# A change to a kernel

A Trainium2 kernel in raw Bass. Each change is traced through the code before it is run; then its result is given, and at the end why.

## The inputs

From the reference program:

~~~python
D_MODEL = 1024
BATCH = 1
SEQ = 256
DEPTH = 2
CHUNK = 64
HG_HEADS = 4
HG_DK = 128
HG_W = HG_HEADS * HG_DK
RET_HEADS = 4
RET_DK = 128
RET_DV = 256
RET_QK = RET_HEADS * RET_DK
RET_V = RET_HEADS * RET_DV
ML_HEADS = 4
ML_DK = 128
ML_DV = 256
ML_QK = ML_HEADS * ML_DK
ML_V = ML_HEADS * ML_DV
CONV_W = 4
D_FF = 4 * D_MODEL
EPS = 1e-6
GATE_CAP = 15.0
ROPE_BASE = 10000.0
N_EVEN = (DEPTH + 1) // 2
N_ODD = DEPTH // 2
EVEN_IN = 4 * HG_W + 2 * RET_QK + 2 * RET_V
EVEN_OUT = HG_W + RET_V
ODD_IN = 2 * ML_QK + 2 * ML_V + 2 * ML_HEADS
DEPTH_2 = 1
DN_HEADS = 4
DN_HEAD_DIM = 128
DN_WIDTH = DN_HEADS * DN_HEAD_DIM
DN_CONV = 4
DN_CHUNK = 64
MB_HEADS = 8
MB_HEAD_DIM = 64
MB_WIDTH = MB_HEADS * MB_HEAD_DIM
MB_BLOCK = 256
MB_TOPK = 3
MB_QCHUNK = 32
N_BRANCH = 2
IN_COLS = 4 * DN_WIDTH + 2 * DN_HEADS + 4 * MB_WIDTH + N_BRANCH * D_MODEL
NORM_EPS = 1e-6
_drawn_inputs = setup_inputs
def setup_inputs(seed=0):
    out = dict(first_inputs(seed))
    for name, value in second_inputs(seed + 1).items():
        if name != "x":
            out[name + "_2"] = value
    return out
def setup_inputs(seed=0):
    import zlib
    import numpy as np
    out = dict(_drawn_inputs(seed))
    spreads = {}
    factors = {'hg_lower_bound': 2.918,
     'od_conv_b': 7.428,
     'g_pre_2': 8.0,
     'g_post_2': 8.0,
     'a_log_2': 5.963,
     'dn_norm_g_2': 8.0}
    for name, (base, spread) in spreads.items():
        noise = np.random.default_rng([zlib.crc32(name.encode()), seed]).standard_normal(out[name].shape)
        drawn = base * np.exp(spread * noise) if base else spread * noise
        out[name] = jnp.asarray(drawn.astype(out[name].dtype))
    for name, factor in factors.items():
        out[name] = (out[name] * factor).astype(out[name].dtype)
    return out
~~~

## The kernel

This version passes the check below. Parts that the changes do not touch are left out, as marked.

~~~python
from contextlib import ExitStack
import numpy as np
import concourse.bass as bass
import concourse.mybir as mybir
from concourse.alu_op_type import AluOpType as ALU
F32 = mybir.dt.float32
F32R = mybir.dt.float32r
BF16 = mybir.dt.bfloat16
ACT = mybir.ActivationFunctionType
AX = mybir.AxisListType.X
P = 128
T = 256
TT = T // P
D = 1024
DC = D // P
EPS = 1e-6
H = 4
LEVELS = [1, 2, 4, 8, 16, 32, 64]
CHUNK = 64
# ... lines 20 to 23 left out
def plan_tiles():
# ... lines 25 to 31 left out
    def rows(name, w, r0, n):
# ... lines 33 to 72 left out
TILES = plan_tiles()
FIRST = {}
LAST = {}
# ... lines 76 to 78 left out
    LAST[_t[0]] = _n + 1
# ... lines 80 to 92 left out
def plan_lin():
    g = ["*n0a", "*n0b", "hf", "hq", "hi", "rq", "rk", "rv0", "rv1", "hg", "rg0", "rg1", "*y0a", "*y0b", "*y0c"]
    def mlp(l):
        out = [f"n{l}c0", f"n{l}c1"]
        for i in range(8):
# ... lines 98 to 100 left out
                out.append(f"*up{l}_0")
            if ada_summed(l, i):
# ... lines 103 to 111 stand in the diff
_LIN = plan_lin()
LIN = {name.lstrip("*"): n for n, name in enumerate(_LIN)}
SPECIAL = {name[1:]: n for n, name in enumerate([g for g in _LIN if g[0] == "*"])}
# ... lines 115 to 120 left out
def constants():
    f = np.float32
    s, t = np.arange(P)[:, None], np.arange(P)[None, :]
    ident = np.eye(P, dtype=f)
    ones = np.ones((P, P), f)
    causal = np.concatenate([(s <= t), np.ones((P, P)), (s <= t)], 1).astype(f)
    below = np.where(t <= s, 0.0, NEG)
    block = np.concatenate([below, np.zeros((P, P)), below], 1).astype(f)
    reset = np.broadcast_to(np.arange(T) % CHUNK != 0, (P, T)).astype(f)
    table = {"ident": ident, "ones": ones, "causal": causal, "block": block, "reset": reset}
    dk = 128
# ... lines 132 to 137 left out
    even = {"decay": np.concatenate(decay, 1), "cos": np.concatenate([np.tile(cos, (2, 2))], 1),
            "sin": np.concatenate([np.tile(-sin, (1, 2)), np.tile(sin, (1, 2))], 0)}
    return table, {k: v.astype(f) for k, v in even.items()}
def offsets(table):
    at, out = 0, {}
# ... lines 143 to 146 left out
_C, _CE = constants()
C_AT, C_W = offsets(_C)
# ... lines 149 to 155 stand in the diff
    COL[_k] = _at
    _at += _w
NCOL = _at
ROWS = ["n0post", "n0mpost", "n1post", "n1mpost", "bgate", "gpost"]
O_AT = dict(q=0, k=1024, v=2048, og=4096, w=6144, pt=7680, rows=9216, junk=13568, pre=15616, y=0)
S_AT = dict(k=0, q=1024, v=2048, bq=3072, qg=4096, vb=5120, D=6144, at=7168, X=8192, Y=9216, Pm=10240, am=11264,
            qk=13312, z=14336, rows=15360,
            pre=10240,
# ... lines 164 to 166 left out
            ydn=11264, s=8192, pt=11264, ymb=7168, mix=4096, sig_gm0=8192, sig_gm1=9216)
ARENA = 17920
# ... lines 169 to 174 stand in the diff
        def sb(name, shape, dt=F32):
            return ctx.enter_context(nc.sbuf_tensor(name, shape, dt))
        def sem(name):
            return ctx.enter_context(nc.semaphore(name))
# ... lines 179 to 183 left out
        h_hi = sb("h_hi", [P, 12, T], F32R)
        h_lo = sb("h_lo", [P, 12, T], F32R)
# ... lines 186 to 189 left out
        colbuf = sb("colbuf", [P, NCOL])
        cst = sb("cst", [P, C_W])
# ... lines 192 to 206 stand in the diff
            a, b = CE_AT[name]
            return arena[:, E_AT["even"] + a:E_AT["even"] + b]
# ... lines 209 to 218 left out
        lin_special = sem("lin_special")
        lin_free = [sem(f"lin_free{i}") for i in range(2)]
        act_step = sem("act_step")
        dve_step = sem("dve_step")
# ... lines 223 to 235 left out
        z_out = sem("z_out")
        r_done = sem("r_done")
        rd_ready = sem("rd_ready")
# ... lines 239 to 248 stand in the diff
        conv_ready = sem("conv_ready")
        taps_ready = sem("taps_ready")
# ... lines 251 to 256 left out
        erow_ready = sem("erow_ready")
# ... lines 258 to 265 left out
        cols_done = sem("cols_done")
        cols_read = sem("cols_read")
# ... lines 268 to 296 left out
            def after(s, n=1):
                seen[s.name] = seen.get(s.name, 0) + n
                eng.wait_ge(s, seen[s.name])
            return after
        def filled(eng, name):
            if name in SPECIAL:
                eng.wait_ge(lin_special, SPECIAL[name] + 1)
            else:
                eng.wait_ge(tile_used, ORDINAL[LAST[name]])
        def pair(name):
            return lin[LIN[name] % 2]
        def freed(name):
            return lin_free[LIN[name] % 2]
        def read_out(eng, name):
            eng.wait_ge(freed(name), LIN[name] // 2 + 1)
# ... lines 312 to 367 left out
        def _(pe):
            after = counter(pe)
            late = []
            def open_pair(name):
                g = LIN[name]
                if g >= 2:
                    pe.wait_ge(lin_free[g % 2], g // 2)
# ... lines 375 to 377 left out
            def passes(dst, st_hi, st_lo, mv_hi, mv_lo, first, last):
                pe.matmul(dst, st_hi, mv_hi, start=first, stop=False)
                pe.matmul(dst, st_hi, mv_lo, start=False, stop=False)
                return pe.matmul(dst, st_lo, mv_hi, start=False, stop=last)
# ... lines 382 to 392 left out
            def project_token_major(name, halves=(0, 1), token_tiles=(0, 1)):
                if 0 in halves:
                    open_pair(name)
                for i in halves:
                    hi, lo = split_tile(FIRST[name] + i)
                    for t in token_tiles:
                        for k in range(4):
                            h = [part[:, t * P:(t + 1) * P] for part in chunk(4 * i + k)]
                            mm = passes(pair(name)[:, t * 512:(t + 1) * 512], *h,
                                        hi[:, k * 512:(k + 1) * 512], lo[:, k * 512:(k + 1) * 512],
                                        i == 0 and k == 0, i == 1 and k == 3)
                    if 1 in token_tiles:
                        mm.then_inc(tile_used, 1)
# ... lines 406 to 519 left out
            def chunk(k):
                for first, name in list(late):
                    if first <= k < first + 4:
                        read_out(pe, name)
                        late.remove((first, name))
                return h_hi[:, k, :], h_lo[:, k, :]
# ... lines 526 to 625 left out
            def first_turned(names, done):
                return lambda b: turned(0, b, names, done)
# ... lines 628 to 642 stand in the diff
                        mm = pe.transpose(acc[:, at:at + H], row(w, base)[:, t * P:(t + 1) * P], ident[0:H, 0:H])
                mm.then_inc(cols_done, 1)
            def to_all_partitions(name, w, t0=0, n=T, base=O_AT["rows"]):
                open_pair(name)
                for h in range(H):
                    sel = ident[0:H, h:h + 1].to_broadcast([H, P])
# ... lines 649 to 665 stand in the diff
                k, q = (arena[:, O_AT[n] + h * T:O_AT[n] + (h + 1) * T] for n in "kq")
                pe.matmul(acc[:, h * 512:h * 512 + T], k[:, 0:P], q, start=True, stop=True)
# ... lines 668 to 681 left out
            mm.then_inc(lin_special, 1)
# ... lines 683 to 693 left out
            def at(name, n=P, off=0):
                return arena[:, S_AT[name] + off:S_AT[name] + off + n]
            def srow(i):
                return row(i, S_AT["rows"])
            def fill(name, half):
                (project_feature_major if name in ("dk", "dq", "dv", "bq", "bk") else project_token_major)(name, (half,))
            def sum_squares(src):
# ... lines 701 to 703 left out
                mm.then_inc(cols_done, 1)
            def inverse_lengths(name):
                open_pair(name)
                after(diag_ready)
                for i in range(8):
# ... lines 709 to 719 stand in the diff
            fill("dv", 0)
            after(cols_read)
            sum_squares("sqq")
            fill("dv", 1)
# ... lines 724 to 730 stand in the diff
            after(l2_done, 2)
            for i in range(8):
                k = at("k", P, i * P)
# ... lines 734 to 736 left out
            def head_transposes(name, src):
                open_pair(name)
                for t in range(TT):
                    for h in range(H):
                        i = t * H + h
                        mm = pe.transpose(pair(name)[:, i * P:(i + 1) * P], at(src, P, h * T + t * P), ident)
                mm.then_inc(lin_special, 1)
            head_transposes("dkt", "k")
            fill("bq", 0)
            to_all_partitions("deg", 3, P, P, base=S_AT["rows"])
            fill("bq", 1)
            after(silu_ready, 3)
            head_transposes("dvt", "v")
            fillers = [(n, i) for n in ("bk", "bv", "bz", "gd0") for i in range(2)]
# ... lines 751 to 872 left out
        def _(act):
# ... lines 874 to 876 left out
            def link(ins):
                steps[0] += 1
                ins.then_inc(act_step, 1)
                act.wait_ge(act_step, steps[0])
            def split_until(n):
                for j in range(split_next[0], min(n, n_tiles)):
                    if is_ada(j):
                        continue
                    o = ORDINAL[j]
                    act.wait_ge(loaded[j % RAW], 16 * (j // RAW + 1))
                    if o >= SPLIT:
                        act.wait_ge(tile_used, o - SPLIT + 1)
                    act.copy(w_hi[:, o % SPLIT, :], raw[:, j % RAW, :]).then_inc(hi_done, 1)
                split_next[0] = max(split_next[0], min(n, n_tiles))
            def ahead(name):
                split_until(past(name, 3))
# ... lines 893 to 911 left out
            def boundary(name, names, gain, bias=None):
# ... lines 913 to 922 left out
                def h_part(t, b):
                    after(xt_done)
                    for k in range(4 * b, 4 * b + 4):
                        ins = act.activation(h_hi[:, k, t * P:(t + 1) * P], pair(names[t])[:, k * P:(k + 1) * P], ACT.Identity,
                                             scale=gain(k), bias=0.0 if bias is None else bias(k))
# ... lines 928 to 957 left out
            def lead_out(name, t, func, scaled=True):
# ... lines 959 to 965 left out
                act.activation(arena[:, z:z + 512], acc[:, t * 512:(t + 1) * 512], func,
                               scale=r_of(t) if scaled else 1.0).then_inc(z_out, 1)
# ... lines 968 to 972 left out
            def to_h(names, gain, bias=None, dst=h_hi, first=0):
                for i, name in enumerate(names):
                    filled(act, name)
                    for c in range(4):
                        k = first + 4 * i + c
                        ins = act.activation(dst[:, k, :], pair(name)[:, c * T:(c + 1) * T], ACT.Identity,
                                             scale=gain(k), bias=0.0 if bias is None else bias(k))
# ... lines 980 to 988 left out
            def mlp(l):
# ... lines 990 to 994 left out
                for i in range(8):
# ... lines 996 to 999 left out
                    if i == 0:
                        filled(act, name)
                        act.copy(r, pair(name)[:, :]).then_inc(freed(name), 1)
# ... lines 1003 to 1016 left out
            split_until(1)
# ... lines 1018 to 1029 stand in the diff
            filled(act, "hf")
            act.activation(ev("Z0"), pair("hf")[:, :], ACT.Sigmoid).then_inc(freed("hf"), 1)
            ahead("hq")
            filled(act, "hq")
            act.activation(ev("qs"), pair("hq")[:, :], ACT.Silu).then_inc(freed("hq"), 1)
# ... lines 1035 to 1038 left out
            act.copy(ev("vhg"), pair("hi")[:, :]).then_inc(freed("hi"), 1)
            def level_exp():
                after(diff_ready)
                act.activation(ev("D"), ev("D"), ACT.Exp).then_inc(decay_ready, 1)
            def swap_halves(name):
# ... lines 1044 to 1048 left out
                act.copy(arena[64:128, E_AT["ghg"]:E_AT["ghg"] + 1024], pair(name)[0:64, :]).then_inc(swap_ready, 1)
            def copy_out(name, dst, func=ACT.Copy):
                ahead(name)
                filled(act, name)
                act.activation(dst.rearrange("p (t c) -> p t c", t=TT) if len(dst.shape) == 2 else dst,
                               pair(name)[:, :].rearrange("p (t c) -> p t c", t=TT), func).then_inc(freed(name), 1)
# ... lines 1055 to 1088 left out
            def row(i, base=O_AT["rows"]):
                return arena[0:H, base + i * T:base + (i + 1) * T]
            def conv_silu(dst, bias=None):
                after(conv_ready)
                silu(dst, bias)
# ... lines 1094 to 1098 left out
            def odd_half(name, j):
                return arena[:, O_AT[name]:O_AT[name] + 2048].rearrange("p (t c) -> p t c", t=TT)[:, :, j * 512:(j + 1) * 512]
            def scaled_out(name, dst, func=ACT.Copy):
                ahead(name)
                filled(act, name)
                for t in range(TT):
                    ins = act.activation(dst[:, t, :], pair(name)[:, t * 512:(t + 1) * 512], func, scale=r_of(t))
                ins.then_inc(freed(name), 1)
            split_until(past("mq", 2))
            lead_out("mq", 0, ACT.Copy)
# ... lines 1109 to 1133 stand in the diff
            head_squares(256, O_AT["junk"])
            split_until(LAST["mo1"] + 2)
# ... lines 1136 to 1143 left out
            def at(name, n=1024, off=0):
                return arena[:, S_AT[name] + off:S_AT[name] + off + n]
            def srow(i):
                return row(i, S_AT["rows"])
            def root_lengths():
                after(ms_ready)
                act.activation(stat[:, 32:40], stat[:, 16:24], ACT.Sqrt).then_inc(sd_ready, 1)
# ... lines 1151 to 1176 stand in the diff
            split_until(LAST["dz"] + 4)
            copy_out("dv", at("pre", 1024, 2048))
            filled(act, "dbeta")
            act.copy(at("beta"), pair("dbeta")[:, :]).then_inc(freed("dbeta"), 1)
# ... lines 1181 to 1186 left out
            act.activation(at("D"), at("D"), ACT.Exp).then_inc(w_exp_ready, 1)
            split_until(LAST["dv"] + 4)
# ... lines 1189 to 1195 stand in the diff
            ins.then_inc(freed("dvt"), 1)
            split_until(LAST["bq"] + 4)
            after(p_done)
            act.copy(at("X"), acc[:, 0:1024]).then_inc(inv_ready, 1)
            evac = {2: "bk", 4: "bv", 6: "bz"}
            for l in range(2, 8):
                split_until(LAST["bq"] + 3 + l)
                after(p_done)
                act.copy(at("Pm"), acc[:, 0:1024]).then_inc(p_copied, 1)
# ... lines 1205 to 1208 left out
            act.activation(at("wt", 512), acc[:, 512:1024], ACT.Copy, scale=-1.0).then_inc(wt_ready, 1)
            after(s_done)
            act.copy(at("S", 512), acc[:, 1024:1536]).then_inc(wt_ready, 1)
# ... lines 1212 to 1237 left out
        def _(dve):
# ... lines 1239 to 1241 left out
            def link(ins):
                steps[0] += 1
                ins.then_inc(dve_step, 1)
                dve.wait_ge(dve_step, steps[0])
            def split_until(n):
                for j in range(split_next[0], min(n, n_tiles)):
                    r = raw[:, j % RAW, :]
                    if is_ada(j):
                        i, part = int(TILES[j][0][3:]), TILES[j][4] // 512
# ... lines 1251 to 1270 left out
            def ahead(name):
                split_until(past(name, 3))
# ... lines 1273 to 1324 left out
            def boundary(name, names, gain, bias=None):
                row = rowbuf[:, :]
# ... lines 1327 to 1343 left out
                def h_part(t, b):
# ... lines 1345 to 1348 left out
                    def src(k):
# ... lines 1350 to 1399 left out
            for t in range(TT):
                scales_in(t)
# ... lines 1402 to 1417 stand in the diff
            for r in range(3):
                ins = dve.tensor_tensor(stat[:, 60 + 4 * r:64 + 4 * r], hl[:, r, :], stat[:, 84:88], ALU.subtract)
# ... lines 1420 to 1427 left out
            dve.wait_ge(freed("hf"), LIN["hf"] // 2 + 1)
# ... lines 1429 to 1433 left out
            dve.tensor_scalar(ev("k"), ev("Z0"), -1.0, 1.0, ALU.mult, ALU.add).then_inc(z_ready, 1)
# ... lines 1435 to 1441 left out
            def diffs(l):
# ... lines 1443 to 1453 left out
                def end(c):
                    return b[:, :, c, 63:64].to_broadcast([P, H, 64])
# ... lines 1456 to 1475 left out
            def keep(l):
# ... lines 1477 to 1482 left out
                src = acc[:, a:a + 1024].rearrange("p (n t) -> p n t", n=8)
# ... lines 1484 to 1587 left out
            def ada_columns(i):
# ... lines 1589 to 1592 left out
                else:
                    j = 4 * (i - 2)
                    dst = ada_col[:, 8 + j:12 + j]
                    dve.tensor_tensor(dst, p, col("bscale", j, 4), ALU.add).then_inc(freed(f"ada{i}"), 1)
# ... lines 1597 to 1603 left out
            def row(i, base=O_AT["rows"]):
                return arena[0:H, base + i * T:base + (i + 1) * T]
            def conv(name, pre, dst, weight, chunk, taps=4):
                read_out(dve, name)
                for j in reversed(range(taps)):
                    o = taps - 1 - j
                    for b in range(4):
                        src = arena[:, pre + b * T:pre + (b + 1) * T - o]
                        d = arena[:, dst + b * T + o:dst + (b + 1) * T]
                        w = col(weight, (chunk + b) * taps + j)
                        if o == 0:
                            ins = dve.tensor_scalar(d, src, w, None, ALU.mult)
                        else:
                            ins = dve.scalar_tensor_tensor(d, src, w, d, ALU.mult, ALU.add)
# ... lines 1618 to 1668 stand in the diff
                src = pair("mrow")[:, h * T:(h + 1) * T]
                dve.tensor_scalar(w3[:, h, 0:T], src, stat[:, 56 + h:57 + h], 0.0, ALU.subtract, ALU.max)
                ins = dve.tensor_scalar(w3[:, h, T:T + P], src[:, P:T], stat[:, 60 + h:61 + h], 0.0, ALU.subtract, ALU.max)
# ... lines 1672 to 1678 stand in the diff
            after(sc_done)
            pt3 = arena[:, O_AT["pt"]:O_AT["pt"] + 1536].rearrange("p (h t) -> p h t", h=H)
# ... lines 1681 to 1684 left out
            dve.tensor_copy(stat[:, 80:88], pair("mden")[:, 0:8]).then_inc(freed("mden"), 1)
# ... lines 1686 to 1692 left out
            dve.tensor_scalar(stat[:, 16:24], stat[:, 16:24], 1.0 / 256, EPS, ALU.mult, ALU.add).then_inc(ms_ready, 1)
# ... lines 1694 to 1700 left out
            scaled_heads(256, y_odd, (0, 1),
                         lambda t, h: arena[:, O_AT["og"] + t * D + h * 256:O_AT["og"] + t * D + (h + 1) * 256]).then_inc(o_used, 1)
# ... lines 1703 to 1707 left out
            dve.tensor_tensor(y_last, y_last, half(arena[:, O_AT["og"]:O_AT["og"] + 2 * D], 1), ALU.mult).then_inc(o_used, 1)
# ... lines 1709 to 1714 left out
            def at(name, n=1024, off=0):
                return arena[:, S_AT[name] + off:S_AT[name] + off + n]
# ... lines 1717 to 1723 stand in the diff
            def lengths(reads):
                after(cols_done)
                dve.tensor_scalar(stat[:, 16:24], acc[:, 0:8], EPS, None, ALU.add).then_inc(cols_read, 1)
                dve.wait_ge(cols_read, reads)
                dve.engine_nop().then_inc(ms_ready, 1)
# ... lines 1729 to 1731 left out
                dve.tensor_tensor(at("dia").rearrange("p (n t) -> p n t", n=8), over_blocks(ident), r8, ALU.mult).then_inc(diag_ready, 1)
            def normalised(name, dst, scale):
                filled(dve, name)
                dve.scalar_tensor_tensor(at(dst), at(dst), scale, pair(name)[:, :], ALU.mult, ALU.mult).then_inc(freed(name), 1)
# ... lines 1736 to 1750 stand in the diff
            dve.tensor_tensor(less[:, :, 0, :], g[:, :, 0, :], end(0), ALU.subtract)
            dve.tensor_copy(less[:, :, 1, :], g[:, :, 1, :])
            dve.tensor_copy(whole[:, :, 0, :], g[:, :, 0, :])
            link(dve.tensor_tensor(whole[:, :, 1, :], g[:, :, 1, :], end(0), ALU.add))
# ... lines 1755 to 1765 stand in the diff
            filled(dve, "drow")
            for h in range(H):
# ... lines 1768 to 1772 left out
            ins.then_inc(freed("drow"), 1)
            read_out(dve, "drow")
            dve.engine_nop().then_inc(w_diff_ready, 1)
# ... lines 1776 to 1780 left out
            ins.then_inc(freed("dkt"), 1)
            read_out(dve, "dkt")
            dve.engine_nop().then_inc(kbg_ready, 1)
# ... lines 1784 to 1786 left out
            dve.tensor_tensor(at("qg", 512).rearrange("p (h t) -> p h t", h=H), q3,
                              pair("deg")[:, 0:512].rearrange("p (h t) -> p h t", h=H), ALU.mult).then_inc(freed("deg"), 1)
# ... lines 1789 to 1792 left out
            link(dve.tensor_tensor(d8, d8, over_blocks(const_of("causal")[:, 0:P]), ALU.mult))
            read_out(dve, "dbeta")
            link(dve.tensor_tensor(at("at"), at("D"), at("beta"), ALU.mult))
            after(sc_done)
            dve.tensor_tensor(at("qk"), at("D"), acc[:, 1024:2048], ALU.mult)
            dve.tensor_tensor(at("at"), at("at"), acc[:, 0:1024], ALU.mult).then_inc(at_ready, 1)
# ... lines 1799 to 1837 left out
            def gated(i, gate):
# ... lines 1839 to 1843 left out
                else:
                    own = acc[:, i * 1024:(i + 1) * 1024].rearrange("p (t c) -> p t c", t=TT)
# ... lines 1846 to 1873 left out
def _host_layout(i):
# ... lines 1875 to 1894 left out
    def put(name, v):
        cols[0:v.shape[0], COL[name]:COL[name] + v.shape[1]] = v
# ... lines 1897 to 1910 left out
    put("bshift", chunks(b[0:D]))
    put("bscale", chunks(b[D:2 * D]))
# ... lines 1913 to 1921 stand in the diff
            "masks": level_masks(), "x_in": np.asarray(i["x"])}
# ... lines 1923 to 1932 left out
~~~

## The check

Each version is built for the chip and then run in the instruction-level simulator with its race detector on. The run must end, and the outputs must be finite and agree with the reference within bounds. A version can fail by a data race, a semaphore race, a deadlock, NaN or inf, wrong values, a read of memory that it has not written, or a refusal by the build. The simulator fills memory that was never written with NaN and refuses most reads of bytes that still belong to an earlier tile.

## Change 1, to the kernel above

~~~diff
--- before.py
+++ after.py
@@ -103,9 +103,9 @@
                 out.append("*" + ada_summed(l, i))
         return out
     g += mlp(0)
-    g += ["n1a0", "n1a1", "*mrowg", "*mq", "mk", "mv0", "mv1", "*mrow", "mo0", "*mden", "mo1", "*y1a", "*y1b"]
+    g += ["n1a0", "n1a1", "*mq", "mk", "mv0", "mv1", "*mrow", "mo0", "*mden", "mo1", "*y1a", "*y1b"]
     g += mlp(1)
-    g += ["n2a0", "n2a1", "*drowg", "*dk", "dq", "dz", "*dkn", "dv", "*dqn", "*dbeta", "*drow", "*dkt", "bq",
+    g += ["n2a0", "n2a1", "*dk", "dq", "dz", "*dkn", "dv", "*dqn", "*dbeta", "*drow", "*dkt", "bq",
           "*deg", "*dvt", "bk", "bv", "bz", "gd0", "*gate", "gd1", "*dyt", "*bt0", "*bt1", "*bt2",
           "gm0", "*by", "gm1", "*byt", "*y2a", "*y2b"]
     return g
@@ -149,7 +149,7 @@
 CE_AT, CE_W = offsets(_CE)
 COLS = [("n0g", 8), ("n0m", 8), ("n1g", 8), ("n1m", 8), ("gpre", 8), ("hlb", 12), ("hgn", 1), ("retn", 2), ("mln", 2),
         ("dnn", 1), ("convw", 32), ("convb", 8), ("convd", 48), ("bshift", 8), ("bscale", 8), ("c", 8),
-        ("wg1", 64), ("wg2", 64), ("gateb", 2), ("alog", 1), ("dtb", 1)]
+        ("wg1", 64), ("wg2", 64), ("gateb", 8), ("alog", 4), ("dtb", 8)]
 COL = {}
 _at = 0
 for _k, _w in COLS:
@@ -169,6 +169,8 @@
 E_AT = dict(qs=0, k=1024, b=2048, D=3072, Z0=4096, Z1=5120, scd=6144, sco=7168, vhg=7680, rq=8704, rk=9728,
             ghg=10752, rv=11776, gret=13824, even=15872, y=0, pt=3072, junk=4608)
 LEAD = dict(xs=8192, bias=4096, z=11264, diag=17408, r=17664)
+GATE = dict(z=0, src=16, mag=24, e=32, q=40, q2=48, sp=56, sum=64, ealog=72)
+GATE_ACC = dict(z=1536, sum=1552, m=1568, row=1664, brow=1024)
 SUMS = ["ev_out", "down0_7", "od_out", "down1_7", "out"]
 def build(nc, weights, cols, rows, const, const_even, masks, x_in, out, stop=None):
     with ExitStack() as ctx:
@@ -192,15 +194,20 @@
         msk = sb("msk", [P, 8 * P], mybir.dt.uint16)
         stat = sb("stat", [P, 160])
         ada_col = sb("ada_col", [P, 16])
+        gat = sb("gat", [P, 80])
         arena = sb("arena", [P, ARENA])
         lin = [ctx.enter_context(nc.psum_tensor(f"lin{i}", [P, 1024], F32)) for i in range(2)]
         acc = ctx.enter_context(nc.psum_tensor("acc", [P, 2048], F32))
-        wg_hi, wg_lo = (h[:, 8:12, :].rearrange("p c t -> p (c t)").rearrange("p (k m) -> p k m", k=DC) for h in (h_hi, h_lo))
+        wg_hi, wg_lo = (h[:, 8, 0:64].rearrange("p (k m) -> p k m", k=DC) for h in (h_hi, h_lo))
         def col(name, i=0, n=1, rows_=P):
             return colbuf[0:rows_, COL[name] + i:COL[name] + i + n]
         def const_of(name, rows_=P):
             return cst[0:rows_, C_AT[name][0]:C_AT[name][1]]
         ident, ones = const_of("ident"), const_of("ones")
+        def gate(name, n=8):
+            return gat[:, GATE[name]:GATE[name] + n]
+        def by_tile(ap):
+            return ap.rearrange("p (t h) -> p t h", t=TT)
         def ev(name, n=1024, off=0):
             return arena[:, E_AT[name] + off:E_AT[name] + off + n]
         def ev_const(name):
@@ -239,10 +246,15 @@
         rb_done = sem("rb_done")
         r_ready = sem("r_ready")
         tanh_done = sem("tanh_done")
-        zero_ready = sem("zero_ready")
+        gates_done = sem("gates_done")
+        z_gate = sem("z_gate")
+        sp_ready = sem("sp_ready")
+        cum_done = sem("cum_done")
+        c_gate = sem("c_gate")
+        crow_done = sem("crow_done")
+        crow_ready = sem("crow_ready")
         wg_hi_ready = sem("wg_hi_ready")
         wg_ready = sem("wg_ready")
-        tanh_ready = sem("tanh_ready")
         abs_ready = sem("abs_ready")
         exp_ready = sem("exp_ready")
         rows_ready = sem("rows_ready")
@@ -628,15 +640,32 @@
             accumulate_rows("ev_out", chunk, True, True, {1: lambda: transposes(["y0b"], y_even, 4), 2: last_heads},
                             first_turned(("n0c0", "n0c1"), 0))
             mlp(0, first_turned(("n1a0", "n1a1"), 1))
-            def gate_rows(name):
-                open_pair(name)
+            def gates():
                 after(wg_ready)
-                for k in range(DC):
-                    mm = passes(pair(name)[:, 0:T], wg_hi[:, k, :], wg_lo[:, k, :], *chunk(k), k == 0, k == DC - 1)
-                mm.then_inc(lin_special, 1)
+                for t in range(TT):
+                    at = GATE_ACC["z"] + 8 * t
+                    for k in range(DC):
+                        h = [part[:, k, t * P:(t + 1) * P] for part in (h_hi, h_lo)]
+                        mm = passes(acc[:, at:at + 8], *h, wg_hi[:, k, :], wg_lo[:, k, :], k == 0, k == DC - 1)
+                mm.then_inc(gates_done, 1)
             def row(i, base=O_AT["rows"]):
                 return arena[0:H, base + i * T:base + (i + 1) * T]
-            def to_columns(which, base=O_AT["rows"]):
+            def gate_sums():
+                after(sp_ready)
+                at = GATE_ACC["sum"]
+                tri = const_of("causal")[:, 0:P]
+                for t in range(TT):
+                    o = acc[:, at + 4 * t:at + 4 * t + 4]
+                    if t == 1:
+                        pe.matmul(o, ones, gate("sp")[:, 0:4], start=True, stop=False)
+                    mm = pe.matmul(o, tri, gate("sp")[:, 4 * t:4 * t + 4], start=t == 0, stop=True)
+                mm.then_inc(cum_done, 1)
+            def turned_columns(at, src):
+                for t in range(TT):
+                    o = at + t * P
+                    mm = pe.transpose(acc[0:H, o:o + P], src[:, 4 * t:4 * t + 4], ident)
+                return mm
+            def to_columns(which, base):
                 for i, w in enumerate(which):
                     for t in range(TT):
                         at = (i * TT + t) * H
@@ -649,17 +678,24 @@
                     mm = pe.matmul(pair(name)[:, h * n:(h + 1) * n], sel, row(w, base)[:, t0:t0 + n], start=True, stop=True)
                 mm.then_inc(lin_special, 1)
             lead("mq", ("n1a0", "n1a1"), 1)
-            gate_rows("mrowg")
+            gates()
             broadcast_r()
             lead_turned("mq")
             project_feature_major("mk")
-            project_token_major("mv0")
+            gate_sums()
+            project_token_major("mv0", (0,))
+            after(c_gate)
+            turned_columns(GATE_ACC["row"], stat[:, 56:64]).then_inc(crow_done, 1)
+            project_token_major("mv0", (1,))
             project_token_major("mv1", (0,))
-            after(rows_ready)
+            after(crow_ready)
+            for t in range(TT):
+                at = GATE_ACC["m"] + t * H
+                mm = pe.transpose(acc[:, at:at + H], row(8)[:, t * P:(t + 1) * P], ident[0:H, 0:H])
+            mm.then_inc(cols_done, 1)
+            to_all_partitions("mrow", 8)
+            project_token_major("mv1", (1,))
             after(r_ready)
-            to_columns((7, 9))
-            project_token_major("mv1", (1,))
-            to_all_partitions("mrow", 8)
             after(silu_ready, 2)
             after(cols_read)
             for h in range(H):
@@ -709,11 +745,14 @@
                     mm = pe.matmul(pair(name)[:, i * P:(i + 1) * P], ones, at("dia", P, i * P), start=True, stop=True)
                 mm.then_inc(lin_special, 1)
             lead("dk", ("n2a0", "n2a1"), 3, True)
-            gate_rows("drowg")
+            gates()
             lead_turned("dk")
             fill("dq", 0)
             fill("dq", 1)
             sum_squares("sqk")
+            after(sp_ready)
+            turned_columns(GATE_ACC["brow"], stat[:, 128:136])
+            turned_columns(GATE_ACC["row"], gate("sum")).then_inc(crow_done, 1)
             fill("dz", 0)
             inverse_lengths("dkn")
             fill("dz", 1)
@@ -724,7 +763,7 @@
             inverse_lengths("dqn")
             after(erow_ready)
             after(cols_read)
-            to_columns((7, 8, 4, 3, 0), S_AT["rows"])
+            to_columns((7, 8, 4, 3), S_AT["rows"])
             to_all_partitions("dbeta", 0, base=S_AT["rows"])
             to_all_partitions("drow", 7, base=S_AT["rows"])
             after(cols_read)
@@ -1018,12 +1057,7 @@
             act.wait_ge(s_small, 32)
             to_h(["n0a", "n0b"], lambda k: col("n0g", k))
             def gate_weights(name):
-                if name == "wg1":
-                    act.wait_ge(zero_ready, 1)
-                w = col(name, 0, 64).rearrange("p (k g h) -> p k g h", g=2, h=H)
-                for g in range(2):
-                    ins = act.copy(wg_hi[:, :, 32 * g:32 * g + H], w[:, :, g, :])
-                ins.then_inc(wg_hi_ready, 1)
+                act.copy(wg_hi, col(name, 0, 64).rearrange("p (k m) -> p k m", k=DC)).then_inc(wg_hi_ready, 1)
             after(diff_ready)
             act.activation(stat[:, 72:84], stat[:, 60:72], ACT.Exp).then_inc(decay_ready, 1)
             ahead("hf")
@@ -1109,25 +1143,27 @@
             lead_out("mq", 1, ACT.Copy)
             ahead("mq")
             all_partitions_out()
-            read_out(act, "mrowg")
-            after(tanh_ready)
-            act.activation(row(0), row(0), ACT.Tanh, scale=1 / 15.0, bias=stat[0:H, 60:61])
-            act.activation(row(1), row(1), ACT.Tanh, scale=1 / 15.0, bias=stat[0:H, 61:62]).then_inc(tanh_done, 1)
+            after(z_gate)
+            act.activation(gate("z", 16), gate("z", 16), ACT.Tanh, scale=1 / 15.0).then_inc(tanh_done, 1)
             copy_out("mq", arena[:, O_AT["pre"]:O_AT["pre"] + 1024])
+            after(abs_ready)
+            act.activation(gate("e"), gate("mag"), ACT.Exp, scale=-1.0).then_inc(exp_ready, 1)
+            split_until(LAST["mq"] + 4)
+            split_until(LAST["mq"] + 5)
             conv_silu(O_AT["q"], ("convb", 0))
             ahead("mk")
-            after(abs_ready)
-            act.activation(row(3), row(2), ACT.Exp, scale=-1.0).then_inc(exp_ready, 1)
             split_until(LAST["mk"] + 4)
+            split_until(LAST["mv0"] + 3)
+            conv_silu(O_AT["k"], ("convb", 4))
             scaled_out("mv0", odd_half("v", 0))
-            conv_silu(O_AT["k"], ("convb", 4))
             split_until(LAST["mv0"] + 4)
             act.wait_ge(cols_read, 1)
             act.activation(stat[:, 72:80], stat[:, 64:72], ACT.Exp).then_inc(exp_ready, 1)
-            scaled_out("mv1", odd_half("v", 1))
+            split_until(LAST["mv1"] + 3)
             after(w_diff_ready)
             w = arena[:, O_AT["w"]:O_AT["w"] + 1536]
             act.activation(w, w, ACT.Exp, scale=-1.0).then_inc(w_exp_ready, 1)
+            scaled_out("mv1", odd_half("v", 1))
             split_until(LAST["mv1"] + 4)
             scaled_out("mo0", odd_half("og", 0), ACT.Sigmoid)
             after(o_done)
@@ -1151,26 +1187,26 @@
             lead_out("dk", 0, ACT.Copy, False)
             ahead("dk")
             lead_out("dk", 1, ACT.Copy, False)
-            filled(act, "drowg")
-            act.activation(srow(0), pair("drowg")[0:H, 0:T], ACT.Sigmoid)
-            act.activation(srow(1), pair("drowg")[32:32 + H, 0:T], ACT.Identity, bias=col("dtb", 0, 1, H)).then_inc(freed("drowg"), 1)
             copy_out("dk", at("pre"))
+            after(z_gate)
+            act.activation(by_tile(stat[:, 128:136]), by_tile(gate("z", 16))[:, :, 0:4], ACT.Sigmoid)
+            act.activation(gate("ealog", 4), col("alog", 0, 4), ACT.Exp)
+            after(abs_ready)
+            act.activation(gate("e"), gate("mag"), ACT.Exp, scale=-1.0).then_inc(exp_ready, 1)
+            split_until(LAST["dk"] + 4)
             conv_silu(S_AT["k"])
             act.wait_ge(silu_ready, 3)
             act.activation(at("sqk"), at("k"), ACT.Square).then_inc(l2_sq, 1)
-            split_until(LAST["dk"] + 4)
+            copy_out("dq", at("pre", 1024, 1024))
             root_lengths()
-            copy_out("dq", at("pre", 1024, 1024))
+            after(crow_done, 2)
+            act.copy(srow(0), acc[0:H, GATE_ACC["brow"]:GATE_ACC["brow"] + T])
             split_until(LAST["dq"] + 4)
             conv_silu(S_AT["q"])
             act.wait_ge(silu_ready, 4)
             act.activation(at("sqq"), at("q"), ACT.Square).then_inc(l2_sq, 1)
-            after(abs_ready)
-            act.activation(stat[0:H, 60:61], col("alog", 0, 1, H), ACT.Exp)
-            act.activation(srow(3), srow(2), ACT.Exp, scale=-1.0).then_inc(exp_ready, 1)
             copy_out("dz", at("z"), ACT.Silu)
-            act.wait_ge(rows_ready, 2)
-            act.wait_ge(exp_ready, 3)
+            act.wait_ge(rows_ready, 1)
             act.activation(srow(3), srow(9), ACT.Exp)
             act.activation(srow(4), srow(2), ACT.Exp).then_inc(erow_ready, 1)
             root_lengths()
@@ -1189,7 +1225,6 @@
             act.wait_ge(v_conv, 3)
             silu(S_AT["v"])
             copy_out("bq", at("bq"))
-            act.wait_ge(cols_read, 4)
             filled(act, "dvt")
             for i in range(8):
                 ins = act.activation(at("vb", P, i * P), pair("dvt")[:, i * P:(i + 1) * P], ACT.Copy, scale=stat[:, 128 + i:129 + i])
@@ -1402,16 +1437,9 @@
             split_until(1)
             to_h(["n0a", "n0b"], lambda k: col("n0g", k))
             def gate_weights(name):
-                if name == "wg1":
-                    eight = ident.rearrange("p (o m) -> p o m", o=1).to_broadcast([P, DC, P])
-                    link(dve.tensor_scalar(wg_lo, eight, 0.0, None, ALU.mult))
-                    dve.tensor_scalar(wg_hi, eight, 0.0, None, ALU.mult).then_inc(zero_ready, 1)
                 after(wg_hi_ready)
-                w = col(name, 0, 64).rearrange("p (k g h) -> p k g h", g=2, h=H)
-                for g in range(2):
-                    own = slice(32 * g, 32 * g + H)
-                    ins = dve.tensor_tensor(wg_lo[:, :, own], w[:, :, g, :], wg_hi[:, :, own].bitcast(F32), ALU.subtract)
-                ins.then_inc(wg_ready, 1)
+                w = col(name, 0, 64).rearrange("p (k m) -> p k m", k=DC)
+                dve.tensor_tensor(wg_lo, w, wg_hi.bitcast(F32), ALU.subtract).then_inc(wg_ready, 1)
             hl = col("hlb", 0, 12).rearrange("p (r h) -> p r h", r=3)
             link(dve.tensor_tensor(stat[:, 84:88], hl[:, 0, :], hl[:, 1, :], ALU.max))
             link(dve.tensor_tensor(stat[:, 84:88], stat[:, 84:88], hl[:, 2, :], ALU.max))
@@ -1618,51 +1646,54 @@
                     if j > 0:
                         link(ins)
                 ins.then_inc(conv_ready, 1)
-            def log1p_exp(src, mag, e, z, z2, dst):
-                dve.scalar_tensor_tensor(mag, src, -1.0, src, ALU.mult, ALU.max).then_inc(abs_ready, 1)
+            def rest_of_log1p():
+                q, q2, e, sp = (gate(n) for n in ("q", "q2", "e", "sp"))
                 after(exp_ready)
-                link(dve.tensor_scalar(z2, e, 2.0, None, ALU.add))
-                link(dve.reciprocal(z, z2))
-                link(dve.tensor_tensor(z, z, e, ALU.mult))
-                link(dve.tensor_tensor(z2, z, z, ALU.mult))
-                link(dve.tensor_scalar(dst, z2, 1.0 / 17, None, ALU.mult))
+                link(dve.tensor_scalar(q2, e, 2.0, None, ALU.add))
+                link(dve.reciprocal(q, q2))
+                link(dve.tensor_tensor(q, q, e, ALU.mult))
+                link(dve.tensor_tensor(q2, q, q, ALU.mult))
+                link(dve.tensor_scalar(sp, q2, 1.0 / 17, None, ALU.mult))
                 for i in range(7, 0, -1):
-                    link(dve.scalar_tensor_tensor(dst, dst, 1.0 / (2 * i + 1), z2, ALU.add, ALU.mult))
-                link(dve.scalar_tensor_tensor(dst, dst, 1.0, z, ALU.add, ALU.mult))
-                link(dve.tensor_scalar(z2, src, 0.0, None, ALU.max))
-                link(dve.scalar_tensor_tensor(dst, dst, 2.0, z2, ALU.mult, ALU.add))
-            dve.tensor_scalar(stat[0:H, 60:62], col("gateb", 0, 2, H), 1 / 15.0, None, ALU.mult).then_inc(tanh_ready, 1)
-            ahead("mq")
+                    link(dve.scalar_tensor_tensor(sp, sp, 1.0 / (2 * i + 1), q2, ALU.add, ALU.mult))
+                link(dve.scalar_tensor_tensor(sp, sp, 1.0, q, ALU.add, ALU.mult))
+                link(dve.tensor_scalar(q2, gate("src"), 0.0, None, ALU.max))
+                link(dve.scalar_tensor_tensor(sp, sp, 2.0, q2, ALU.mult, ALU.add))
+            def magnitude():
+                src = gate("src")
+                dve.scalar_tensor_tensor(gate("mag"), src, -1.0, src, ALU.mult, ALU.max).then_inc(abs_ready, 1)
+            link(dve.memset(row(5), 1.0))
+            split_until(LAST["mq"] + 3)
+            after(gates_done)
+            for t in range(TT):
+                at = GATE_ACC["z"] + 8 * t
+                ins = dve.scalar_tensor_tensor(gate("z", 16)[:, 8 * t:8 * t + 8], acc[:, at:at + 8], stat[:, 10 + t:11 + t],
+                                               col("gateb", 0, 8), ALU.mult, ALU.add)
+            ins.then_inc(z_gate, 1)
+            after(tanh_done)
+            th = by_tile(gate("z", 16))
+            link(dve.tensor_scalar(by_tile(gate("src")), th[:, :, 4:8], -15.0, None, ALU.mult))
+            magnitude()
+            conv("mq", O_AT["pre"], O_AT["q"], "convw", 0)
+            rest_of_log1p()
+            dve.engine_nop().then_inc(sp_ready, 1)
+            split_until(LAST["mq"] + 5)
+            after(cum_done)
+            link(dve.tensor_copy(gate("sum"), acc[:, GATE_ACC["sum"]:GATE_ACC["sum"] + 8]))
+            dve.scalar_tensor_tensor(by_tile(stat[:, 56:64]), th[:, :, 0:4], 15.0, by_tile(gate("sum")), ALU.mult, ALU.add).then_inc(c_gate, 1)
             after(r_ready)
-            filled(dve, "mrowg")
-            dve.tensor_tensor(row(0), pair("mrowg")[0:H, 0:T], arena[0:H, LEAD["r"]:LEAD["r"] + T], ALU.mult)
-            dve.tensor_tensor(row(1), pair("mrowg")[32:32 + H, 0:T], arena[32:32 + H, LEAD["r"]:LEAD["r"] + T],
-                              ALU.mult).then_inc(freed("mrowg"), 1)
-            conv("mq", O_AT["pre"], O_AT["q"], "convw", 0)
-            ahead("mk")
-            after(tanh_done)
-            link(dve.tensor_scalar(row(1), row(1), -15.0, None, ALU.mult))
-            log1p_exp(row(1), row(2), row(3), row(4), row(5), row(6))
-            split_until(LAST["mk"] + 4)
-            link(dve.tensor_scalar(row(6), row(6), -1.0, None, ALU.mult))
-            link(dve.memset(row(10), 1.0))
-            link(dve.tensor_tensor_scan(row(11), row(10), row(6), 0.0, ALU.mult, ALU.add))
-            link(dve.scalar_tensor_tensor(row(7), row(0), 15.0, row(11), ALU.mult, ALU.subtract))
-            link(dve.tensor_tensor_scan(row(8), row(10), row(7), 0.0, ALU.mult, ALU.max))
-            link(dve.tensor_tensor(row(9), row(11), row(8), ALU.add))
-            dve.tensor_scalar(row(9), row(9), -1.0, None, ALU.mult).then_inc(rows_ready, 1)
-            ahead("mv0")
             every = arena[:, LEAD["r"]:LEAD["r"] + T].rearrange("p (o t) -> p o t", o=1).to_broadcast([P, 4, T])
             filled(dve, "mk")
             pre = arena[:, O_AT["pre"] + 1024:O_AT["pre"] + 2048]
             dve.tensor_tensor(pre.rearrange("p (c t) -> p c t", c=4), pair("mk")[:, :].rearrange("p (c t) -> p c t", c=4), every,
                               ALU.mult).then_inc(freed("mk"), 1)
             conv("mk", O_AT["pre"] + 1024, O_AT["k"], "convw", 4)
-            split_until(LAST["mv0"] + 4)
+            ahead("mk")
+            after(crow_done)
+            dve.tensor_tensor_scan(row(8), row(5), acc[0:H, GATE_ACC["row"]:GATE_ACC["row"] + T], 0.0, ALU.mult, ALU.max).then_inc(crow_ready, 1)
+            split_until(LAST["mv0"] + 3)
             after(cols_done)
-            dve.tensor_copy(stat[:, 56:72], acc[:, 0:16]).then_inc(cols_read, 1)
-            dve.wait_ge(cols_read, 1)
-            ahead("mv1")
+            dve.tensor_tensor(stat[:, 64:72], gate("sum"), acc[:, GATE_ACC["m"]:GATE_ACC["m"] + 8], ALU.subtract).then_inc(cols_read, 1)
             filled(dve, "mrow")
             w3 = arena[:, O_AT["w"]:O_AT["w"] + 1536].rearrange("p (h t) -> p h t", h=H)
             for h in range(H):
@@ -1672,7 +1703,7 @@
             ins.then_inc(freed("mrow"), 1)
             read_out(dve, "mrow")
             dve.engine_nop().then_inc(w_diff_ready, 1)
-            split_until(LAST["mv1"] + 4)
+            split_until(LAST["mv1"] + 3)
             after(w_exp_ready)
             cm = const_of("causal").rearrange("p (o t) -> p o t", o=1).to_broadcast([P, H, 384])
             link(dve.tensor_tensor(w3, w3, cm, ALU.mult))
@@ -1717,7 +1748,17 @@
             def srow(i):
                 return row(i, S_AT["rows"])
             ahead("dk")
+            after(gates_done)
+            z16 = by_tile(gate("z", 16))
+            bias = col("dtb", 0, 8).rearrange("p (o h) -> p o h", o=1).to_broadcast([P, TT, 8])
+            dve.tensor_tensor(z16, by_tile(acc[:, GATE_ACC["z"]:GATE_ACC["z"] + 16]), bias, ALU.add).then_inc(z_gate, 1)
+            dve.wait_ge(z_gate, 2)
+            link(dve.tensor_copy(by_tile(gate("src")), z16[:, :, 4:8]))
+            magnitude()
             conv("dk", S_AT["pre"], S_AT["k"], "convd", 4)
+            rest_of_log1p()
+            ealog = gate("ealog", 4).rearrange("p (o h) -> p o h", o=1).to_broadcast([P, TT, 4])
+            dve.scalar_tensor_tensor(by_tile(gate("sum")), by_tile(gate("sp")), -1.0, ealog, ALU.mult, ALU.mult).then_inc(sp_ready, 1)
             split_until(LAST["dk"] + 4)
             def over_blocks(m):
                 return m.rearrange("p (o t) -> p o t", o=1).to_broadcast([P, 8, P])
@@ -1736,15 +1777,9 @@
                 read_out(dve, name)
                 dve.engine_nop().then_inc(l2_done, 1)
             lengths(2)
-            ahead("dq")
-            conv("dq", S_AT["pre"] + 1024, S_AT["q"], "convd", 0)
-            normalised("dkn", "k", 1.0)
-            split_until(LAST["dq"] + 4)
-            read_out(dve, "drowg")
-            log1p_exp(srow(1), srow(2), srow(3), srow(4), srow(5), srow(6))
-            ahead("dz")
-            link(dve.tensor_scalar(srow(1), srow(6), stat[0:H, 60:61], -1.0, ALU.mult, ALU.mult))
-            link(dve.tensor_tensor_scan(srow(7), const_of("reset", H), srow(1), 0.0, ALU.mult, ALU.add))
+            after(crow_done)
+            link(dve.tensor_tensor_scan(srow(7), const_of("reset", H), acc[0:H, GATE_ACC["row"]:GATE_ACC["row"] + T], 0.0,
+                                        ALU.mult, ALU.add))
             g, less, whole, rest = (srow(i).rearrange("p (t a m) -> p t a m", t=TT, a=2) for i in (7, 8, 9, 2))
             def end(a):
                 return g[:, :, a, 63:64].to_broadcast([H, TT, 64])
@@ -1755,11 +1790,16 @@
             for a in range(2):
                 ins = dve.tensor_tensor(rest[:, :, a, :], end(1), less[:, :, a, :], ALU.subtract)
             ins.then_inc(rows_ready, 1)
+            ahead("dq")
+            conv("dq", S_AT["pre"] + 1024, S_AT["q"], "convd", 0)
+            normalised("dkn", "k", 1.0)
+            split_until(LAST["dq"] + 4)
+            ahead("dz")
             lengths(3)
             split_until(LAST["dz"] + 4)
             ahead("dv")
             after(cols_done)
-            dve.tensor_copy(stat[:, 96:136], acc[:, 0:40]).then_inc(cols_read, 1)
+            dve.tensor_copy(stat[:, 96:128], acc[:, 0:32]).then_inc(cols_read, 1)
             dve.wait_ge(cols_read, 4)
             link(dve.tensor_tensor(stat[:, 136:140], stat[:, 124:128], stat[:, 132:136], ALU.mult))
             normalised("dqn", "q", 128 ** -0.5)
@@ -1913,9 +1953,9 @@
     put("c", chunks(i["c_2"][0]))
     put("wg1", mats["od_w_in"][:, 3072:3080].reshape(8, P, 8).transpose(1, 0, 2).reshape(P, 64))
     put("wg2", mats["w_in"][:, 2048:2056].reshape(8, P, 8).transpose(1, 0, 2).reshape(P, 64))
-    put("gateb", np.asarray(i["od_gate_b"][0]).T)
-    put("alog", np.asarray(i["a_log_2"][0])[:, None])
-    put("dtb", np.asarray(i["dt_bias_2"][0])[:, None])
+    put("gateb", np.broadcast_to(np.asarray(i["od_gate_b"][0]).reshape(1, 8), (P, 8)))
+    put("alog", np.broadcast_to(np.asarray(i["a_log_2"][0])[None, :], (P, 4)))
+    put("dtb", np.broadcast_to(np.concatenate([np.zeros(4, np.float32), np.asarray(i["dt_bias_2"][0])])[None, :], (P, 8)))
     rows = np.stack([g[0, 1], g[0, 3], g[1, 1], g[1, 3], b[2 * D:], np.asarray(i["g_post_2"][0])])
     return {"weights": weights, "cols": cols, "rows": np.ascontiguousarray(rows),
             "const": np.concatenate(list(_C.values()), 1), "const_even": np.concatenate(list(_CE.values()), 1),
~~~

### Trace

1. Hunks in order.
- The group list drops `*mrowg` and `*drowg`; LIN and SPECIAL are renumbered.
- COLS widens `gateb`, `alog` and `dtb`. GATE and GATE_ACC are new, with SBUF `gat` [P, 80]; `wg_hi`/`wg_lo` shrink to chunk 8, columns 0:64.
- Semaphores: seven added, `zero_ready` and `tanh_ready` removed.
- PE: `gates`, `gate_sums`, `turned_columns` write acc banks 2 and 3; the mv0/mv1 halves are reordered; `to_columns` loses row 0.
- ACT: gate arithmetic moves to [P, 16] columns, and splits and evacuations move.
- DVE: row arithmetic becomes column arithmetic, with two scans reading PSUM.
- Host: the three constants are broadcast over partitions.

2. Names and shapes. Is every `gat` slice in range? z 0:16, src 16:24, mag 24:32, e 32:40, q 40:48, q2 48:56, sp 56:64, sum 64:72, ealog 72:76: inside 80 and disjoint. The integer `at` bound in the PE and DVE bodies is replaced by `def at` before the third section uses it as a function. SBUF grows by 320 bytes for `gat` and 64 for `colbuf`, which is small.

3. Weights. `wg_hi` is [P, 8, 8], copied from a 64-column view, and `wg_lo` is the difference after `wg_hi_ready`. No padding remains to be read, since `wg_hi[:, k, :]` is exactly eight written columns; the zero fill is therefore unnecessary. Does ACT's copy now run ahead of the PE's old reads of chunk 8? The call sites of `gate_weights` are left out, so this rests on unseen lines.

4. `gates()`: for t=0, columns 1536:1544, k=0 starts and k=7 stops; for t=1, 1544:1552. The groups run one after the other, so the second start's clearing of the bank's bits (the Trainium skill's PSUM page: bits, not data) harms nothing. Output is 128 tokens by 8 from stationary h [128,128] and moving [128,8]: legal. It reads h without `chunk`, so it skips the `late` waits; `lead("mq", …)` stands before it and projects from the same h, but its body is left out.

5. First DVE read. `after(gates_done)` precedes both reads of acc bank 3. The scalar `stat[:, 10 + t:11 + t]` must hold r; its writer is unseen. If it is an earlier DVE instruction, `link(dve.memset(row(5), 1.0))` puts a completed instruction between. `z_gate` goes to 1, ACT applies Tanh in place, `tanh_done` goes to 1, then src and mag, `abs_ready` 1, `exp_ready` 1. Each hop has its wait.

6. Values: is the sign right? The old row 11 was the scan of -sp, and row 7 was 15·tanh minus it. Now sum is +cumsum(sp) and stat 56:64 is 15·th + sum: equal. The old row 9, -(F+m), is now `gate("sum")` minus m: equal. The matmul uses causal(s<=t) as stationary, so token t sums s<=t; for t=1 `ones` over tile 0 starts and the triangle accumulates with start False in the same columns. That gives the running total. Gate order g*4+h agrees with `reshape(1, 8)` and with th[:, :, 0:4] and 4:8.

7. Bank 3 handshakes in the mq part, by value:
- `sp_ready` 1, then gate_sums at 1552:1560, `cum_done` 1, DVE copies, `c_gate` 1.
- Transposes to partitions 0:4, columns 1664:1920, `crow_done` 1; DVE scans them into row(8), `crow_ready` 1.
- PE writes 1568:1576, `cols_done` 1; DVE subtracts, `cols_read` 1; PE then passes `after(cols_read)` before the score matmuls reach bank 3.

PE and DVE alternate strictly, so the page's bank-collision rule is kept here. stat 56:64 carries `c_gate` only; DVE reads it after `crow_done`, which the PE raised after waiting for `c_gate`, so it is landed.

8. Arena. row(5) is 10496:10752. LEAD z starts at 11264; xs starts at 8192, and 256 by 1024 tokens would take 2048 columns, to 10240. Its real size is in left-out lines. row(8), 11264:11520, does overlap LEAD z, but it is written after `crow_done`, which follows `lead_turned("mq")` on the PE.

9. Deadlock in the mq part? SPLIT is unseen; 4 is a cautious assumption, with two tiles a group.
- ACT's `LAST["mq"] + 5` then needs the first mk tile used; the PE reaches mk after gates, broadcast_r and lead_turned, and DVE already split to `LAST["mq"] + 3`.
- gate_sums needs `sp_ready`, which needs `exp_ready`, issued before those ACT splits.
- ACT's `LAST["mv0"] + 3` needs mv0's half 0, issued after gate_sums with its tile within DVE's +3.
- mv0 half 1 and mv1 half 0 are within DVE's `LAST["mq"] + 5`.
- `mrow` takes mv0's pair, so it needs `scaled_out("mv0")`; that needs conv of mk, which needs mk and r and stands on DVE behind `after(cum_done)`.
- mv1 half 1 lies within `LAST["mv0"] + 3`, and ACT's wait on `w_diff_ready` depends on mrow, issued before that half.

No cycle appears.

10. The dk part: `gates_done` 2, `z_gate` 2; ACT forms beta in stat 128:136 and ealog before `exp_ready` 3. DVE's rest_of_log1p waits for 3, so ealog is written before use. gate("sum") = -sp·ealog, `sp_ready` 2. PE transposes beta into bank 2 and g into bank 3, `crow_done` 2. ACT waits with count 2 from zero, DVE reaches 2 with its second wait. ACT reads bank 2 and DVE bank 3: different banks. `tensor_tensor_scan` takes one SBUF and one PSUM tensor, which the one-PSUM-input rule allows.

11. Are the PE's next writes to those banks ordered? ACT's srow(0) copy precedes its `erow_ready` increment, and DVE's scan precedes `rows_ready` 1, on which ACT waits. The PE waits for `erow_ready` before to_columns. No mq-side `rows_ready` remains, so 1 is right. srow(9) ends at 17920, the arena's end.

12. Order of dk waits: ACT does `copy_out("dq", …)` before root_lengths; dq's halves precede sum_squares on the PE, so it fills. The PE's `sp_ready` wait needs conv dk and the exp, both free of it. diag_ready comes before DVE waits for `crow_done`. dkn needs dq freed, done by ACT. This runs.

13. `cols_read` still counts 1, 2, 3, 4. The copy is now 32 columns to stat 96:128, with row 3's tile 1 at 124:128 as used. The dropped `act.wait_ge(cols_read, 4)` guarded beta; ACT now writes beta itself, and `filled(act, "dvt")` follows a PE that waited for `cols_read`. DVE reads 132:136 after `exp_ready` 3.

14. Weighing. No fault followed from the printed lines. The riskiest new access is DVE's scan of bank 3 between PE writes, closed by `after(crow_done)` and `crow_ready`. What stays open is the unseen call site of `gate_weights`, the extent of xs, and SPLIT. The forecast is that this version passes.

Verdict before the run: it passes the check (chance of passing: 75 in 100).

### Result

The version passed the check.

## Why change 1 passed

A near version failed with a data race:

~~~text
RaceCondition: Single-core race (core 0)
WRITE(arena) without proper synchronization with prior op WRITE(arena) which is DVE instruction #308, but this WRITE is only synchronized with DVE instructions through #306.
Prior Instruction I-7747 : DVE Memset out=[dt.float32@arena_set+11776:[[17920, 4], [1, 256]]] mode=Const constant=1065353216  update:S[dve_step]++1
Current Instruction I-6585 : ACT Activation wait:S[r_done]>=4 out=[dt.float32@arena_set+11776:[[17920, 128], [1, 512]]] in=[dt.float32@acc_set+512:[[2048, 128], [1, 512]], 0, dt.float32@stat_set+11:[[160, 128], [1, 1]], 0] func=ActivationFunctionType.Copy  update:S[z_out]++1
~~~

From that version to this one (the hunks that bear on the fault; 11 others are left out):

~~~diff
--- before.py
+++ after.py
@@ -1663,5 +1663,5 @@
                 src = gate("src")
                 dve.scalar_tensor_tensor(gate("mag"), src, -1.0, src, ALU.mult, ALU.max).then_inc(abs_ready, 1)
-            link(dve.memset(row(10), 1.0))
+            link(dve.memset(row(5), 1.0))
             split_until(LAST["mq"] + 3)
             after(gates_done)
@@ -1691,5 +1691,5 @@
             ahead("mk")
             after(crow_done)
-            dve.tensor_tensor_scan(row(8), row(10), acc[0:H, GATE_ACC["row"]:GATE_ACC["row"] + T], 0.0, ALU.mult, ALU.max).then_inc(crow_ready, 1)
+            dve.tensor_tensor_scan(row(8), row(5), acc[0:H, GATE_ACC["row"]:GATE_ACC["row"] + T], 0.0, ALU.mult, ALU.max).then_inc(crow_ready, 1)
             split_until(LAST["mv0"] + 3)
             after(cols_done)
~~~

The easiest place to break is the row of ones that DVE now sets early: `link(dve.memset(row(5), 1.0))` stands before `after(gates_done)` in its block. No printed wait there orders it against `lead_out("mq", 1, ACT.Copy)`. It is therefore safe against that write only because the bytes differ.

With rows at 9216 and 256 columns each, row(5) is 10496:10752. LEAD z starts at 11264, and its tile 1 lies at 11776:12288, as the message prints.

The near version used `row(10)`, which is 11776:12032, inside that tile on partitions 0 to 3. The message names the pair: the DVE Memset (instruction #308) and the ACT Copy scaled by stat column 11, with ACT synchronised with DVE only through #306. That match is exact. The rule comes from the message: two writes to the same bytes need an ordering.

In the kernel before the change, `row(10)` was safe there. Its memset came after `after(tanh_done)`, and ACT issues that Tanh after both `lead_out` calls.

`row(8)`, 11264:11520, also overlaps z, but its scan follows `after(crow_done)`, which PE raises after `lead_turned("mq")`.

If the near version ran on, its scan would likely have used z values as multipliers, or z would have held ones; not run.

The trace in hindsight. Step 8 decided it: it set `row(5)` at 10496:10752 against LEAD z from 11264, and closed `row(8)` by `after(crow_done)`. It did not say that the memset is unordered, and step 14 ranked the bank 3 scan riskiest instead. Left-out lines or a guess carried step 3 (the `gate_weights` call sites), step 4 (`lead`), step 8 (the extent of xs) and step 9 (SPLIT taken as 4). Step 10's count of 3 for `exp_ready` on DVE also needs an earlier wait in left-out lines. The pass settles these doubts for the simulator: no race or hang was found and the values agreed. It settles nothing about a chip.

To carry over. When a scratch write is moved ahead of the waits that used to precede it, compute its byte range and compare it with every buffer another engine may still be filling or reading at that point.
